# A change to a kernel

A Trainium2 kernel in raw Bass. Each change is traced through the code before it is run; then its result is given, and at the end why.

## The inputs

From the reference program:

~~~python
D_MODEL = 1024
BATCH = 1
SEQ = 256
DEPTH = 1
D_MIX = D_MODEL
D_A = D_MIX // 2
D_B = D_MIX - D_A
N_HEADS_A = 8
HEAD_DIM_A = D_A // N_HEADS_A
N_GROUPS_B = 8
GROUP_DIM_B = D_B // N_GROUPS_B
CHUNK = 128
CONV_WIDTH = 31
D_IN = 2 * D_A + 2 * D_B
D_FF = -(-8 * D_MODEL // (3 * 256)) * 256
N_MOD = 6
EPS = 1e-6
CHUNK_2 = 64
MIX_WIDTH = D_MODEL
POOL_WIDTH = MIX_WIDTH // 2
POOL_WINDOWS = (2, 4, 8, 16)
POOL_GROUP = POOL_WIDTH // len(POOL_WINDOWS)
ATTN_HEADS = 8
HEAD_DIM = (MIX_WIDTH - POOL_WIDTH) // ATTN_HEADS
ATTN_WIDTH = ATTN_HEADS * HEAD_DIM
IDX_HEADS = 8
IDX_DIM = 64
TOPK_MAX = 256
Q_BLOCK = 128
ROPE_THETA = 10000.0
MEM_TOKENS = 256
MEM_HEADS = 4
MEM_HEAD_DIM = 128
MEM_WIDTH = MEM_HEADS * MEM_HEAD_DIM
N_GROUPS = 4
EXPERTS_PER_GROUP = 8
EXPERT_FF = 256
TOP_K_EXPERTS = 2
OFF_POOL = 0
OFF_Q = OFF_POOL + POOL_WIDTH
OFF_K = OFF_Q + ATTN_WIDTH
OFF_V = OFF_K + ATTN_WIDTH
OFF_QI = OFF_V + ATTN_WIDTH
OFF_KI = OFF_QI + IDX_HEADS * IDX_DIM
def setup_inputs(seed=0):
    out = dict(first_inputs(seed))
    for name, value in second_inputs(seed + 1).items():
        if name != "x":
            out[name + "_2"] = value
    return out
def setup_inputs(seed=0):
    import zlib
    import numpy as np
    out = dict(_drawn_inputs(seed))
    spreads = {}
    factors = {'a_ln_g': 3.538,
     'a_ln_b': 6.143,
     'b_conv_b': 2.86,
     'b_gn_b': 3.435,
     'mix_norm_2': 3.475,
     'pool_scale_2': 3.772,
     'q_norm_2': 8.0,
     'k_norm_2': 8.0,
     'idx_k_norm_2': 3.271,
     'xattn_norm_2': 8.0,
     'mem_norm_2': 8.0,
     'xattn_q_norm_2': 8.0,
     'xattn_k_norm_2': 8.0,
     'ffn_norm_2': 3.016,
     'router_group_b_2': 3.31,
     'router_expert_b_2': 6.293}
    for name, (base, spread) in spreads.items():
        noise = np.random.default_rng([zlib.crc32(name.encode()), seed]).standard_normal(out[name].shape)
        drawn = base * np.exp(spread * noise) if base else spread * noise
        out[name] = __import__('jax').numpy.asarray(drawn.astype(out[name].dtype))
    for name, factor in factors.items():
        out[name] = (out[name] * factor).astype(out[name].dtype)
    return out
~~~

## The kernel

This version passes the check below. Parts that the changes do not touch are left out, as marked.

~~~python
from contextlib import ExitStack
import numpy as np
import concourse.bass as bass
from concourse import mybir
F32 = mybir.dt.float32
F32R = mybir.dt.float32r
ALU = mybir.AluOpType
ACT = mybir.ActivationFunctionType
AX = mybir.AxisListType
P = 128
NT = 2
D = 1024
EPS = 1e-6
TAPS = 31
DFF = 2816
NZ = 2632
SLOTS = 8
UNITS = 3
# ... lines 19 to 22 left out
class Engine:
    def __init__(self, sem):
        self.sem, self.count, self.items = sem, 0, []
    def do(self, fn, *args, after=(), signal=True, **kw):
        if signal:
            self.count += 1
        if len(args) == 1 and isinstance(args[0], ByRound):
            args = args[0].args
        self.items.append((fn, args, kw, flat(after), signal))
        return (self.sem, self.count) if signal else None
    def dma(self, fn, dst, src, sem, after=()):
        self.items.append((fn, (dst, src), {}, flat(after), sem))
    def last(self):
        return (self.sem, self.count)
    def emit_round(self, eng, i, per_round):
        seen = {}
        for fn, args, kw, after, signal in self.items:
            for sem, value in after:
                if seen.get(id(sem), -1) < value:
                    eng.wait_ge(sem, i * per_round[id(sem)] + (value + 1))
                    seen[id(sem)] = value
# ... lines 44 to 46 left out
            if signal is True:
                ins.then_inc(self.sem, 1)
            elif signal:
                ins.then_inc(signal, 16)
    def emit(self, eng):
        seen = {}
        for fn, args, kw, after, signal in self.items:
            for sem, value in after:
                if seen.get(id(sem), 0) < value:
                    eng.wait_ge(sem, value)
                    seen[id(sem)] = value
            ins = fn(*args, **kw)
            if signal is True:
                ins.then_inc(self.sem, 1)
# ... lines 61 to 73 left out
        self.view, self.ready, self.free = view, token, None
def bc(ap, axis, shape):
    return ap.unsqueeze(axis).to_broadcast(shape)
class Unit:
    def __init__(self, chunk, view, last):
        self.chunk, self.view, self.last = chunk, view, last
        self.hi = self.lo = self.ready = None
def build(nc, A, out):
    ctx = ExitStack()
    with ctx:
        def sb(name, shape, dt=F32, where=ctx):
            return where.enter_context(nc.sbuf_tensor(name, shape, dt))
        def sem(name):
            return ctx.enter_context(nc.semaphore(name))
        ring = sb("ring", [P, SLOTS, 2048])
        X = sb("X", [P, NT, D])
        XN = sb("XN", [P, NT, D])
        ident = sb("ident", [P, P])
        ones = sb("ones", [P, P])
        Z = sb("Z", [P, NT, NZ])
        SR = sb("SR", [P, 2, 8, 256])
        QT = sb("QT", [P, 4, 256])
        KT = sb("KT", [P, 4, 256])
        PT = sb("PT", [P, 8, 2, P])
        YT = sb("YT", [P, 8, 256])
        KM = sb("KM", [P, 4, 256])
        VM = sb("VM", [P, NT, 512])
        gcol = sb("gcol", [P, 7, 8])
# ... lines 102 to 105 left out
        ss = sb("ss", [P, NT, 2])
        rs = sb("rs", [P, NT])
        most = sb("most", [P, 1], mybir.dt.int32)
        first = ExitStack()
        AH = sb("AH", [P, 8, 256], F32R, first)
        AL = sb("AL", [P, 8, 256], F32R, first)
# ... lines 112 to 115 left out
        CN = sb("CN", [P, 3, 512], F32, first)
        JK = sb("JK", [P, 512], F32, first)
        KI = XN[:, 1, 0:256]
        cr = sb("cr", [P, 8, 32], F32, first)
        colv = sb("colv", [P, 5, 8], F32, first)
        ccol = sb("ccol", [P, 8], F32, first)
# ... lines 122 to 127 left out
        xqk = sb("xqk", [P, 2], F32, first)
        mst = sb("mst", [P, 16], F32, first)
        ps = [ctx.enter_context(nc.psum_tensor(f"ps{i}", [P, 512], F32)) for i in range(8)]
        pe, v, a, g = (Engine(sem(n)) for n in ("s_pe", "s_dve", "s_act", "s_pool"))
        slots = [ring[:, i, :] for i in range(SLOTS)]
        slot_sem = [sem(f"s_slot{i}") for i in range(16)]
        slot_count = [0] * 16
        slot_last = [None] * 16
        slot_turn = [0]
# ... lines 137 to 144 stand in the diff
            s = slot_turn[0] % len(slots)
            slot_turn[0] += 1
            dmas = [(dst(slots[s]), src) for dst, src in parts]
            slot_count[s] += 16 * len(dmas)
            c = Chunk(slots[s], (slot_sem[s], slot_count[s]))
            stream.append((slot_last[s], dmas, s))
            slot_last[s] = c
            return c
        def kn(k, n):
            return lambda s: s[:, 0:k * n].rearrange("p (k n) -> p k n", k=k)
        def rows8(w, c0, n, k0, nk):
# ... lines 156 to 158 left out
        def half(w, n, kh, rows=rows8):
            return load(rows(w, 512 * n, 512, 4 * kh, 4))
        small = []
        def const(dst, src, s):
            small.append((dst, src, s))
        def vop(fn, *args, after=(), chain=True, **kw):
            own = v.last() if chain and v.count else None
            return v.do(fn, *args, after=[own, after], **kw)
        def aop(fn, *args, after=(), chain=True, **kw):
            own = a.last() if chain and a.count else None
            return a.do(fn, *args, after=[own, after], **kw)
        def gop(fn, *args, after=(), chain=True, **kw):
            own = g.last() if chain and g.count else None
            return g.do(fn, *args, after=[own, after], **kw)
        mm, tr = nc.tensor.matmul, nc.tensor.transpose
# ... lines 174 to 188 stand in the diff
        const(YT[0:8, 4, 0:P], A["a_spatial_b"].rearrange("o h t -> (o h) t"), s_c2)
        const(QT[:, :, :].rearrange("p k n -> p (k n)").rearrange("p (h s) -> p h s", h=8),
              A["a_spatial_w"].rearrange("o h t s -> t (o h) s"), s_c2)
        const(gcol[0:64, 6, :], A["out_norm_a_g"].rearrange("o (p k) -> p (o k)", k=8), s_c2)
        const(gcol[64:128, 6, :], A["out_norm_b_g"].rearrange("o (p k) -> p (o k)", k=8), s_c2)
        C2 = 16 * 7
        for i, n in ((2, "mix_norm_2"), (3, "xattn_norm_2")):
            const(gcol[:, i, :], A[n].rearrange("o (k p) -> p (o k)", p=P), s_c3)
        const(rope[:, 0, :, :], A["cos"].rearrange("(t p) d -> p t d", p=P), s_c3)
        const(rope[:, 1, :, :], A["sin"].rearrange("(t p) d -> p t d", p=P), s_c3)
        for i, n in enumerate(("q_norm_2", "k_norm_2", "idx_k_norm_2")):
            const(hn[:, i, :], A[n].to_broadcast([P, 64]), s_c3)
        const(pscol[:, :], A["pool_scale_2"].rearrange("o (g p) -> p (o g)", p=P), s_c3)
        const(wr[:, :, 0:4], A["router_group_w_2"].rearrange("o (p k) n -> p (o k) n", p=P), s_c3)
        const(wr[:, :, 4:36], A["router_expert_w_2"].rearrange("o (p k) n -> p (o k) n", p=P), s_c3)
# ... lines 204 to 210 stand in the diff
        t_one = gop(nc.gpsimd.memset, ones[:, :], 1.0)
        wsv = QT[:, :, :].rearrange("p k n -> p (k n)").rearrange("p (h s) -> p h s", h=8)
        t_ws = gop(nc.gpsimd.affine_select, out=wsv, in_=wsv, compare_op=ALU.is_ge, fill=0.0, base=0,
                   pattern=[[0, 8], [-1, P]], channel_multiplier=1, after=c2)
        def rstd(dst, src, n, after):
            vop(ts, dst, src, 1.0 / n, EPS, ALU.mult, ALU.add, after=after)
            t = aop(act, dst, dst, ACT.Sqrt, after=v.last(), chain=False)
            return vop(nc.vector.reciprocal, dst, dst, after=t)
        ss_free = [None]
        def squares(t, n, after):
            return aop(act, JK[:, :], X[:, t, 512 * n:512 * n + 512], ACT.Square,
                       accum_out=ss[:, t, n:n + 1], after=[after, ss_free[0]])
# ... lines 223 to 226 left out
        def scaled(ready):
            out_ = []
            for t in range(NT):
                if t:
                    out_.append(aop(act, XN[:, t, :], X[:, t, :], ACT.Copy, scale=rs[:, t:t + 1],
                                    after=[ready], chain=False))
                else:
# ... lines 234 to 240 stand in the diff
                for k in (2 * kk, 2 * kk + 1):
                    for t in range(NT):
                        last = k % 2 == 1 and t == 1
                        tok = pe.do(tr, ps[b][:, (k % 2) * 256 + t * P:(k % 2) * 256 + (t + 1) * P],
                                    src(t)[:, cols(k)], ident[:, :], signal=last,
                                    after=[ready[t] if isinstance(ready, list) else ready, t_id, bank_free[b]])
                jobs.append((kk, b, tok))
            return jobs
        cols128 = lambda k: slice(P * k, P * k + P)
        def turn_out(jobs, dst, scale, shift, after, engine="both"):
            done = {}
            for kk, b, tok in jobs:
                these = []
                for k in (2 * kk, 2 * kk + 1):
                    src = ps[b][:, (k % 2) * 256:(k % 2) * 256 + 256]
                    on_act = engine == "act" or (engine == "both" and kk % 2)
                    w = [tok, after]
                    if on_act:
                        if shift is None:
                            these.append(aop(act, dst[:, k, :], src, ACT.Copy, scale=scale[:, k:k + 1],
                                             after=w, chain=False))
                        else:
                            these.append(aop(act, dst[:, k, :], src, ACT.Identity, scale=scale[:, k:k + 1],
                                             bias=shift[:, k:k + 1], after=w, chain=False))
                    elif shift is None:
                        these.append(vop(ts, dst[:, k, :], src, scale[:, k:k + 1], None, ALU.mult,
                                         after=w, chain=False))
                    else:
                        these.append(vop(ts, dst[:, k, :], src, scale[:, k:k + 1], shift[:, k:k + 1],
                                         ALU.mult, ALU.add, after=w, chain=False))
                bank_free[b] = these
                done[kk] = these
            return done
        op_free = [None]
        def split(src, done, kks=range(4)):
            ready = {}
            for kk in kks:
                ks = slice(2 * kk, 2 * kk + 2)
                t1 = aop(act, AH[:, ks, :], src[:, ks, :], ACT.Copy, after=[done[kk], op_free[0]], chain=False)
                t2 = vop(tt, AL[:, ks, :], src[:, ks, :], AH[:, ks, :].bitcast(F32), ALU.subtract,
                         after=[t1, op_free[0]], chain=False)
                ready[2 * kk] = ready[2 * kk + 1] = [t1, t2]
            return ready
        units = []
        n_split, n_used = [0], [0]
        unit_free = [None] * UNITS
# ... lines 287 to 293 left out
        def ahead(unit, m=UNITS - 1):
            if unit is not None:
                n_used[0] = units.index(unit) + 1
            upto = n_used[0] - 1 + m
            while n_split[0] <= min(upto, len(units) - 1):
                u = units[n_split[0]]
                i = n_split[0] % UNITS
                w = u.view.shape[1]
                u.index = i
                u.hi, u.lo = HI[:, i, 0:w], LO[:, i, 0:w]
                t1 = aop(act, u.hi, u.view, ACT.Copy, after=[u.chunk.ready, unit_free[i]], chain=False)
                u.ready = vop(tt, u.lo, u.view, u.hi.bitcast(F32), ALU.subtract, after=[t1, unit_free[i]],
                              chain=False)
                if u.last:
                    u.chunk.free = u.ready
                n_split[0] += 1
        def exact(dst, lh, ll, rh, rl, start, stop, after, signal=False):
            pe.do(mm, dst, lh, rh, start=start, stop=False, signal=False, after=after)
            pe.do(mm, dst, lh, rl, start=False, stop=False, signal=False)
            return pe.do(mm, dst, ll, rh, start=False, stop=stop, signal=signal)
        def declare(w, ns, rows, nk=8, k0=0):
            out_ = []
            for n in ns:
                us = []
                for kh in range(nk // 4):
                    c = load(rows(w, 512 * n, 512, k0 + 4 * kh, 4))
# ... lines 320 to 326 stand in the diff
                    for t in range(NT):
                        pe.do(mm, ps[bb[t]][:, :], ones[0:1, :], bias.view[0:1, 512 * n:512 * n + 512], start=True,
                              stop=False, signal=False, after=[bias.ready, t_one, bank_free[bb[t]]])
                for i, u in enumerate(us):
                    ahead(u)
                    for t in range(NT):
                        for j in range(2):
# ... lines 334 to 341 left out
                            if t == 0:
                                first_tok = tok
                    unit_free[u.index] = tok
                    if background is not None:
                        next(background, None)
                for t in range(NT):
                    bank_free[bb[t]] = evac(n, t, bb[t], (first_tok, evac_tok)[t])
# ... lines 349 to 404 stand in the diff
                for h in (2 * hh, 2 * hh + 1):
                    for t in range(NT):
                        tok = pe.do(tr, ps[b][:, (h % 2) * 256 + t * P:(h % 2) * 256 + t * P + P],
                                    src[:, t, P * h:P * h + P], ident[:, :], signal=(h % 2 == 1 and t == 1),
                                    after=[ready, bank_free[b]])
# ... lines 410 to 466 stand in the diff
                            ALU.add, after=[t_m1, t_sh1, t_xt], chain=False) for k in (2 * kk, 2 * kk + 1)]
        t_op = split(XT, done)
        BC = XN[:, :, :].rearrange("p t (a n) -> p (t a) n", n=512)
        bcs = []
        for i, n in enumerate(("a_ln_g", "a_ln_b", "b_gn_g", "b_gn_b")):
            bcs.append((BC[:, i, :], A[n].to_broadcast([P, 512]), s_bc))
        t_bc = (s_bc, 64)
        Zf = Z[:, :, :].rearrange("p t n -> p (t n)")
        U = Zf[:, 0:1024].rearrange("p (t n) -> p t n", t=2)
        V = Zf[:, 1024:2048].rearrange("p (t n) -> p t n", t=2)
        Y = Zf[:, 2048:4096].rearrange("p (t n) -> p t n", t=2)
        TM = Zf[:, 4096:5120].rearrange("p (t n) -> p t n", t=2)
        YC = flat2(SR[:, 0, :, :])[:, 0:4 * 286].rearrange("p (c n) -> p c n", c=4)
# ... lines 480 to 483 left out
        for ct in range(4):
            tok = pe.do(tr, ps[b][:, 32 * ct:32 * ct + TAPS], YT[0:TAPS, ct, 0:P], ident[0:TAPS, 0:TAPS],
                        signal=False, after=[c2, t_id, bank_free[b]])
        tok = pe.do(tr, ps[b][:, 128:136], YT[0:8, 4, 0:P], ident[0:8, 0:8])
        t_ytfree = tok
# ... lines 489 to 491 left out
        bank_free[b] = [t_cw, t_bs]
        WT = flat2(KT[:, :, :]).rearrange("p (h s) -> p h s", h=8)
        t_wT = []
        for hh in range(2):
            b = take()
            for h in range(4):
                tok = pe.do(tr, ps[b][:, h * P:(h + 1) * P], wsv[:, 4 * hh + h, :], ident[:, :],
                            signal=(h == 3), after=[t_ws, bank_free[b]])
            t = aop(act, WT[:, 4 * hh:4 * hh + 4, :], ps[b][:, :].rearrange("p (h s) -> p h s", h=4), ACT.Copy,
# ... lines 501 to 530 stand in the diff
                     after=[toks[1, ct], c2], chain=False)
            t2 = vop(stt, YC[:, ct, 30:286], ps[b][:, 0:256], bcol[:, ct:ct + 1], SG[:, ct, :],
# ... lines 533 to 538 stand in the diff
                for ct in range(4):
                    src = YC[:, ct, j:j + 256]
                    if j == 0:
                        prev[ct] = vop(ts, CV[:, ct, :], src, cw[:, ct, 0:1], cw[:, ct, 31:32], ALU.mult, ALU.add,
                                       after=[t_y[ct], t_cw, c2, t_pad], chain=False)
# ... lines 544 to 569 stand in the diff
                ALU.add, after=[tok, t_bs], chain=False)
            bank_free[b] = v.last()
# ... lines 572 to 585 stand in the diff
        tm4 = TM[:, :, :].rearrange("p t (c d) -> p t c d", c=8)
        bbs = []
        for t in range(NT):
            b = take()
            for ct in range(4):
                tok = pe.do(tr, ps[b][:, ct * P:(ct + 1) * P], CV[:, ct, t * P:(t + 1) * P], ident[:, :],
                            signal=(ct == 3), after=[prev, bank_free[b]])
# ... lines 593 to 620 left out
        jobs = turn_in(lambda t: Y[:, t, :], v.last())
        t_op = split(YT, turn_out(jobs, YT, gcol[:, 6, :], None, [c1, c2, t_ytfree]))
# ... lines 623 to 658 left out
        t_xn = scaled([t_r, t_bcfree, g.last()])
# ... lines 660 to 662 left out
        jobs = turn_in(lambda t: XN[:, t, :], t_xn)
        t_op = split(YT, turn_out(jobs, YT, colv[:, 4, :], colv[:, 2, :], [t_m2, t_sh2]))
# ... lines 665 to 680 left out
        for i in range(NPAIR + 1):
            if i < NPAIR:
# ... lines 683 to 690 left out
                bb = [take(range(4)), take(range(4))]
# ... lines 692 to 723 left out
        op_free[0] = tok
# ... lines 725 to 739 left out
        nfg.free = v.last()
# ... lines 741 to 750 left out
        jobs = turn_in(lambda t: X[:, t, :], t_x, cols=cols128)
        t_op = split(YT, turn_out(jobs, YT, gcol[:, 2, :], None, c3))
# ... lines 753 to 760 left out
        CG = RT[:, 0:384].rearrange("p (i t d) -> p i t d", i=3, t=2)
        SN = RT[:, 384:768].rearrange("p (i t d) -> p i t d", i=3, t=2)
# ... lines 763 to 823 left out
        unit_free[u.index] = tok
        bg = chainof(heads(2048, 8, 4, rope[:, 0], rope[:, 1], False),
                     heads(2560, 1, 5, CG[:, 2], SN[:, 2], True), mark("qi", box))
        s_k = declare(w2, [2], rows128)
        project(s_q, t_op, z_out, background=bg)
        for _ in bg:
# ... lines 830 to 834 left out
        bg = chainof(heads(512, 8, 1, CG[:, 0], SN[:, 0], True), mark("q", box))
        s_v = declare(w2, [3], rows128)
        s_u = declare(w2, [0], rows128)
        project(s_k, t_op, z_out, background=bg)
# ... lines 839 to 849 left out
        QI = YT[:, 4:8, :]
        t_qiT = turn_heads(2048, QI, box["qi"])
        b = take()
        for r in range(2):
            for t in range(NT):
                tok = pe.do(tr, ps[b][0:64, 256 * r + P * t:256 * r + P * t + P], Z[:, t, 2560:2624],
                            ident[:, :], signal=(t == 1), after=[box["qi"], bank_free[b]])
        aop(act, KI[0:64, :], ps[b][0:64, 0:256], ACT.Copy, after=tok, chain=False)
# ... lines 858 to 864 stand in the diff
                    h = 4 * quad + 2 * i + par
                    tok = pe.do(mm, ps[bb[par]][:, 256 * i:256 * i + W], lhs[64 * par:64 * par + 64, h // 2, P * t:P * t + P],
                                rhs(par, h, W), start=True, stop=True, after=[ready, bank_free[bb[par]]])
            return bb, tok
        R0 = flat2(SR[:, 1, 0:4, :]).rearrange("p (h n) -> p h n", h=8)
        R1 = PT[:, :, :, :].rearrange("p a b c -> p (a b c)").rearrange("p (h n) -> p h n", h=8)
        t_rel = [None, None]
        for t in range(NT):
            W = P * (t + 1)
            R_ = (R0, R1)[t]
            for quad in range(2):
                bb, tok = pair_scores(t, W, QI, lambda par, h, w: KI[64 * par:64 * par + 64, 0:w], [t_qiT, t_ki], quad)
                for par in range(2):
                    src = ps[bb[par]][:, :].rearrange("p (i n) -> p i n", i=2)[:, :, 0:W]
# ... lines 879 to 881 left out
        def index_scores():
            last = [None, None]
            for h in range(8):
                for t in range(NT):
                    W = P * (t + 1)
# ... lines 887 to 896 left out
            for t in range(NT):
                W = P * (t + 1)
                last[t] = vop(nc.vector.memset, SX[0:64, 0, t, W - 64:W], FILL, after=last[t], chain=False)
            for r in range(8):
                for t in range(NT):
                    W = P * (t + 1)
                    last[t] = vop(nc.vector.max, st[:, 48 + 8 * t:56 + 8 * t], SX[:, 0, t, 0:W], after=last[t],
                                  chain=False)
                for t in range(NT):
                    W = P * (t + 1)
# ... lines 907 to 910 left out
            for t in range(NT):
                W = P * (t + 1)
# ... lines 913 to 915 left out
        bg = chainof(bg, heads(1024, 8, 2, CG[:, 1], SN[:, 1], True), mark("k", box), index_scores())
        project(s_v, t_op, z_out, background=bg)
        project(s_u, t_op, z_out, background=bg)
# ... lines 919 to 921 left out
        s_pool = declare(w_o2, [0, 1], rows128, nk=4)
# ... lines 923 to 925 left out
        bb, tk = [], []
        for gi in range(4):
# ... lines 928 to 935 left out
        pm.free = tok
        for gi in range(4):
# ... lines 938 to 944 left out
        pw.free = tok2
        for _ in range(4):
            next(bg, None)
        t_op = split(YT, pool_done, kks=(0, 1))
        project(s_pool, t_op, added(False), background=bg)
        for _ in bg:
# ... lines 951 to 959 left out
        def softmax_start(t, nh, W, ready):
# ... lines 961 to 963 left out
            for h in range(nh):
                t_e = aop(act, SC_[:, h, 0:W], SC_[:, h, 0:W], ACT.Exp, bias=st[:, o + 8 + h:o + 9 + h],
                          accum_out=st[:, o + 16 + h:o + 17 + h], after=v.last(), chain=False)
            return t_e
        def softmax_end(t, nh, t_e, nk, values, vready, dst, ob, PT_, free):
# ... lines 969 to 972 left out
            for h0 in range(0, nh, per):
# ... lines 974 to 980 left out
                src = ps[b][:, :].rearrange("p (i k n) -> p i k n", i=per, k=nk)
# ... lines 982 to 1029 left out
        t1, t_otr = turn_rows(4, t_o)
        t_op = split(YT, {2: t1, 3: t1}, kks=(2, 3))
        project(s_attn, t_op, added(), k0=4)
# ... lines 1033 to 1036 left out
        jobs = turn_in(lambda t: X[:, t, :], t_x, cols=cols128)
        t_op = split(YT, turn_out(jobs, YT, gcol[:, 3, :], None, c3))
        t_rs = row_scale()
        QS = Z[:, :, 0:512]
# ... lines 1041 to 1051 left out
        t_qk, _ = heads_turned(QS, v.last(), QT, xqk[:, 0:1])
# ... lines 1053 to 1069 left out
        t1, t_otr = turn_rows(0, t_o)
        t_op = split(YT, {0: t1, 1: t1}, kks=(0, 1))
# ... lines 1072 to 1083 left out
        t_xn = scaled([t_r, t_xw, t_otr])
        jobs = turn_in(lambda t: XN[:, t, :], t_xn)
# ... lines 1086 to 1110 left out
        gop(nc.gpsimd.iota, desc, pattern=[[-1, 8]], base=8, channel_multiplier=0,
            allow_small_or_imprecise_dtypes=True, after=[tok, t_xw])
        gop(nc.gpsimd.iota, iot128, pattern=[[1, P]], base=0, channel_multiplier=0,
            allow_small_or_imprecise_dtypes=True)
        gop(nc.gpsimd.memset, tri, 1.0)
        gop(nc.gpsimd.affine_select, out=tri, in_=tri, compare_op=ALU.is_gt, fill=0.0, base=0,
            pattern=[[1, P]], channel_multiplier=-1)
# ... lines 1118 to 1144 left out
        aop(act, w2t, w2t, ACT.Exp, after=v.last())
        vop(ts, w1t, w2t, 1.0, None, ALU.add, after=a.last())
# ... lines 1147 to 1162 left out
        tok = pe.do(mm, ps[b][:, 32:64], ones[:, :], As[:, 0, :], start=False, stop=True)
        pe.do(mm, ps[b][:, 64:96], ones[:, :], As[:, 0, :], start=True, stop=False, signal=False)
        tok = pe.do(mm, ps[b][:, 64:96], ones[:, :], As[:, 1, :], start=False, stop=True)
# ... lines 1166 to 1168 left out
        bank_free[b] = vop(tt, rk, rk, ps[b][:, 0:64].rearrange("p (t e) -> p t e", t=2), ALU.add, after=tok)
# ... lines 1170 to 1286 left out
        W = {}
# ... lines 1288 to 1308 left out
        tok = combine(*pend_c)
# ... lines 1310 to 1315 left out
        lp, lv, la, lg = (Engine(sem(n)) for n in ("r_pe", "r_dve", "r_act", "r_sp"))
        s_w = sem("r_load")
# ... lines 1318 to 1330 left out
        start = [(lp.sem, 0), (lv.sem, 0), (la.sem, 0)]
# ... lines 1332 to 1376 left out
        per_round = {id(lp.sem): lp.count, id(lv.sem): lv.count, id(la.sem): la.count, id(s_w): 48}
        s_out = sem("s_out")
        s_go = sem("s_go")
# ... lines 1380 to 1385 left out
        def _(sp):
            for before, dmas, s in stream:
                for sm, val in flat(before.free) if before else []:
                    sp.wait_ge(sm, val)
                for dst, src in dmas:
                    sp.dma_start(dst, src).then_inc(slot_sem[s], 16)
# ... lines 1392 to 1395 left out
            with sp.If(many > CAP):
                sp.sem_inc(s_go, 1)
                with sp.Fori(0, NEXP) as i:
                    sp.wait_ge(lp.sem, i * lp.count + 1)
                    e = i
                    sp.dma_start(kn(8, 256)(wg_), W_g[bass.ds(e, 1)].rearrange("o (p k) f -> p (o k) f", p=P)).then_inc(s_w, 16)
                    sp.dma_start(kn(8, 256)(wu_), W_u[bass.ds(e, 1)].rearrange("o (p k) f -> p (o k) f", p=P)).then_inc(s_w, 16)
                    sp.dma_start(kn(2, D)(wd_), W_d[bass.ds(e, 1)].rearrange("o (p j) d -> p (o j) d", p=P)).then_inc(s_w, 16)
                sp.wait_ge(lv.sem, NEXP * lv.count + 1)
# ... lines 1405 to 1407 left out
        def _(pool):
            g.emit(pool)
            with pool.If(more(pool) > CAP):
                pool.wait_ge(s_go, 1)
                for sm in (lp.sem, lv.sem, la.sem, s_w):
                    pool.sem_inc(sm, 1)
        @block.scalar
        def _(eng):
            for dst, src, s in small:
                eng.dma_start(dst, src, allow_slow_non_contiguous=True).then_inc(s, 16)
# ... lines 1418 to 1451 left out
def kernel(**inputs):
# ... lines 1453 to 1459 left out
    for name in _INS + sorted(tables):
        arr = _np.ascontiguousarray(inputs[name] if name in inputs else tables[name])
        arrays[f"in_{name}_dram"] = arr
        args[name] = nc.dram_tensor(f"in_{name}_dram", arr.shape, _mybir.dt.from_np(arr.dtype),
# ... lines 1464 to 1472 left out
~~~

## The check

Each version is built for the chip and then run in the instruction-level simulator with its race detector on. The run must end, and the outputs must be finite and agree with the reference within bounds. A version can fail by a data race, a semaphore race, a deadlock, NaN or inf, wrong values, a read of memory that it has not written, or a refusal by the build. The simulator fills memory that was never written with NaN and refuses most reads of bytes that still belong to an earlier tile. The race detector takes semaphore waits and drains, with what follows from them, as order. Queue order serves between TensorE's matmuls and transposes, except in the row-tile case below; on another engine it does not order a compute instruction's write after an earlier compute instruction's read, whatever the distance. It also counts as data races, when nothing orders them, two engines on one PSUM bank and 32-partition quadrant, reads included; two matmuls from different row tiles of one tiling mode into one bank and quadrant; and two Pool instructions in which different Q7 cores both read or both write the same 16 partitions, the cores being counted from each operand's start partition. A wait on an engine's compute instruction covers its earlier compute instructions. Most reads of SBUF or PSUM bytes last written under another tensor's name are refused, padding included.

## Change 1, to the kernel above

~~~diff
--- before.py
+++ after.py
@@ -137,8 +137,9 @@
         stream = []
         bank_free = [None] * 8
         turn = [0]
-        def take(banks=range(8)):
-            banks = list(banks)
+        pool_banks = [list(range(8))]
+        def take(banks=None):
+            banks = list(banks or pool_banks[0])
             turn[0] += 1
             return banks[turn[0] % len(banks)]
         def load(*parts):
@@ -174,15 +175,16 @@
         act = nc.scalar.activation
         tt, ts, stt = nc.vector.tensor_tensor, nc.vector.tensor_scalar, nc.vector.scalar_tensor_tensor
         red, copy = nc.vector.tensor_reduce, nc.vector.tensor_copy
+        s_c0, s_cb, s_cb2 = sem("s_c0"), sem("s_cb"), sem("s_cb2")
         s_c1, s_c2, s_c3, s_bc = sem("s_c1"), sem("s_c2"), sem("s_c3"), sem("s_bc")
         p8 = lambda w: w.rearrange("(p k) -> p k", p=P)
+        const(ccol[:, :], A["c"].rearrange("o (p k) -> p (o k)", p=P), s_c0)
         const(X[:, :, :], A["x"].rearrange("o (t p) d -> p (o t) d", p=P), s_c1)
-        const(ccol[:, :], A["c"].rearrange("o (p k) -> p (o k)", p=P), s_c1)
         for i, n in ((4, "mem_norm_2"), (0, "norm1_g"), (1, "norm2_g"), (5, "ffn_norm_2")):
             const(gcol[:, i, :], p8(A[n].rearrange("o d -> (o d)")), s_c1)
         const(xqk[:, 0:1], A["xattn_q_norm_2"].rearrange("o p -> p o"), s_c1)
         const(xqk[:, 1:2], A["xattn_k_norm_2"].rearrange("o p -> p o"), s_c1)
-        C1 = 16 * 8
+        C1 = 16 * 7
         const(bcol[:, :], A["b_in"][0, 1024:2048].rearrange("(k p) -> p k", p=P), s_c2)
         const(YT[0:TAPS, 0:4, 0:P], A["b_conv_w"].rearrange("o j (c p) -> (o j) c p", p=P), s_c2)
         const(cw[:, :, 31], A["b_conv_b"].rearrange("o (c p) -> p (o c)", p=P), s_c2)
@@ -204,7 +206,12 @@
         const(rb[:, 0:4], A["router_group_b_2"].to_broadcast([P, 4]), s_c3)
         const(rb[:, 4:36], A["router_expert_b_2"].to_broadcast([P, 32]), s_c3)
         C3 = 16 * 12
-        c1, c2, c3 = (s_c1, C1), (s_c2, C2), (s_c3, C3)
+        c0, c1, c2, c3 = (s_c0, 16), (s_c1, C1), (s_c2, C2), (s_c3, C3)
+        t_cn = gop(nc.gpsimd.memset, CN[:, :, :], 0.0)
+        for q in range(3):
+            g.dma(nc.gpsimd.dma_start, CN[0:P:32, q, :],
+                  A["ada_b"][0, 2048 * q:2048 * q + 2048].rearrange("(j n) -> j n", j=4), s_cb, after=t_cn)
+        t_cb = (s_cb, 48)
         gop(nc.gpsimd.memset, ident[:, :], 0.0)
         t_id = gop(nc.gpsimd.affine_select, out=ident[:, :], in_=ident[:, :], compare_op=ALU.not_equal,
                    fill=1.0, base=0, pattern=[[-1, P]], channel_multiplier=1)
@@ -234,7 +241,7 @@
                     out_.append(vop(ts, XN[:, t, :], X[:, t, :], rs[:, t:t + 1], None, ALU.mult, after=ready,
                                     chain=False))
             return out_
-        def turn_in(src, ready, cols=lambda k: slice(k, D, 8), kks=range(4), banks=range(8)):
+        def turn_in(src, ready, cols=lambda k: slice(k, D, 8), kks=range(4), banks=None):
             jobs = []
             for kk in kks:
                 b = take(banks)
@@ -320,7 +327,7 @@
                     us += cut(c, 2048)
                 out_.append((n, us))
             return out_
-        def project(strips, ready, evac, bias=None, background=None, k0=0, banks=range(8)):
+        def project(strips, ready, evac, bias=None, background=None, k0=0, banks=None):
             for n, us in strips:
                 bb = [take(banks), take(banks)]
                 if bias is not None:
@@ -349,56 +356,43 @@
             op_free[0] = tok
             return tok
         flat2 = lambda ap: ap.rearrange("p a b -> p (a b)")
-        cm = load((kn(2, D), A["mem_2"].rearrange("o (t p) d -> p (o t) d", p=P)))
-        w_kv = A["xattn_wkv_2"].rearrange("o k n -> (o k) n")
-        kv_strips = declare(w_kv, [0, 1], rows8)
-        MX = cm.view[:, 0:2048].rearrange("p (t d) -> p t d", t=2)
-        HM = PT[:, :, :, :].rearrange("p a b c -> p (a b c)").rearrange("p (k n) -> p k n", k=8)
-        for t in range(NT):
-            for n in range(2):
-                t_x2 = squares(t, n, c1)
-        for t in range(NT):
-            for n in range(2):
-                aop(act, JK[:, :], MX[:, t, 512 * n:512 * n + 512], ACT.Square,
-                    accum_out=mst[:, 2 * t + n:2 * t + n + 1], after=[cm.ready])
-        vop(tt, rs[:, :], ss[:, :, 0], ss[:, :, 1], ALU.add, after=t_x2)
-        ss_free[0] = v.last()
-        rstd(rs[:, :], rs[:, :], D, None)
-        t_xn = scaled(v.last())
-        m4 = mst[:, 0:4].rearrange("p (t n) -> p t n", t=2)
-        vop(tt, mst[:, 4:6], m4[:, :, 0], m4[:, :, 1], ALU.add, after=a.last())
-        rstd(mst[:, 4:6], mst[:, 4:6], D, None)
-        t_mx = [aop(act, MX[:, 0, :], MX[:, 0, :], ACT.Copy, scale=mst[:, 4:5], after=v.last(), chain=False),
-                vop(ts, MX[:, 1, :], MX[:, 1, :], mst[:, 5:6], None, ALU.mult)]
-        jobs = turn_in(lambda t: MX[:, t, :], t_mx)
-        cm.free = jobs[-1][2]
-        t_mT = split(HM, turn_out(jobs, HM, gcol[:, 4, :], None, c1))
-        KS = Z[:, :, 0:512]
-        ahead(None, 3)
-        def kv_out(n, t, b, tok):
-            if n == 0:
-                for h in range(4):
-                    aop(act, JK[:, P * h:P * h + P], ps[b][:, P * h:P * h + P], ACT.Square,
-                        accum_out=mst[:, 8 + 4 * t + h:9 + 4 * t + h], after=[tok], chain=(h == 0))
-                return aop(act, KS[:, t, :], ps[b][:, :], ACT.Copy, after=tok, chain=False)
-            return aop(act, VM[:, t, :], ps[b][:, :], ACT.Copy, after=tok, chain=False)
-        jobs = turn_in(lambda t: XN[:, t, :], t_xn)
-        XT = SR[:, 0, :, :]
-        t_xt = []
-        for kk, b, tok in jobs:
-            t1 = vop(copy, XT[:, 2 * kk:2 * kk + 2, :], ps[b][:, :].rearrange("p (k n) -> p k n", k=2), after=tok,
-                     chain=False)
-            bank_free[b] = t1
-            t_xt.append(t1)
-        t_xnfree = jobs[-1][2]
-        project(kv_strips[0:1], t_mT, kv_out)
-        rstd(mst[:, 8:16], mst[:, 8:16], P, a.last())
-        for t in range(NT):
-            k3 = KS[:, t, :].rearrange("p (h d) -> p h d", h=4)
-            vop(tt, k3, k3, bc(mst[:, 8 + 4 * t:12 + 4 * t], 2, [P, 4, P]), ALU.mult, chain=(t == 0))
-        t_ks = v.last()
-        project(kv_strips[1:2], t_mT, kv_out)
-        t_vm = a.last()
+        t_sil = aop(act, ccol[:, :], ccol[:, :], ACT.Silu, after=c0)
+        t_cr = vop(copy, cr[:, :, :], bc(ccol[:, :], 2, [P, 8, 32]), after=t_sil)
+        pool_banks[0] = list(range(7))
+        def ada_half(w, q, kh):
+            return (q, kh, [half(w, 4 * q + j, kh) for j in range(4)])
+        def ada(part, dst=None, bias=None):
+            q, kh, cs = part
+            for k in range(4):
+                for j in range(4):
+                    tok = pe.do(mm, ps[7][32 * j:32 * j + 32, :], cr[:, 4 * kh + k, :],
+                                cs[j].view[:, k * 512:(k + 1) * 512], start=(kh == 0 and k == 0),
+                                stop=(kh == 1 and k == 3), signal=(k == 3), after=[t_cr, cs[j].ready, bank_free[7]])
+                    if k == 3:
+                        cs[j].free = tok
+            if kh == 1:
+                bank_free[7] = vop(tt, CN[:, dst, :], ps[7][:, :], CN[:, dst, :], ALU.add, after=[tok, bias],
+                                   chain=False)
+                return bank_free[7]
+        def columns(q, j0, ready, dst, free=None):
+            b = take()
+            for h in range(2):
+                r = 32 * (j0 + h)
+                for k in range(8):
+                    tok = pe.do(mm, ps[b][64 * h:64 * h + 64, k:k + 1], CN[r:r + 1, q, k:512:8],
+                                ones[r:r + 1, 0:1], start=True, stop=True, signal=(k == 7),
+                                after=[ready, t_one, bank_free[b]])
+            t = aop(act, colv[:, dst, :], ps[b][:, 0:8], ACT.Copy, after=[tok, free], chain=False)
+            bank_free[b] = t
+            return t
+        def spread(q, j0, ready, n):
+            b = take()
+            r = 32 * (j0 + n)
+            tok = pe.do(mm, ps[b][:, :], ones[r:r + 1, :], CN[r:r + 1, q, :], start=True, stop=True,
+                        after=[ready, t_one, bank_free[b]])
+            return b, tok
+        def modscale(dst, sc, gi, after):
+            return vop(stt, colv[:, dst, :], colv[:, sc, :], 1.0, gcol[:, gi, :], ALU.add, ALU.mult, after=after)
         def heads_turned(src, ready, dst, scale):
             for hh in range(2):
                 b = take()
@@ -410,57 +404,48 @@
                 bank_free[b] = aop(act, dst[:, 2 * hh:2 * hh + 2, :], ps[b][:, :].rearrange("p (h n) -> p h n", h=2),
                                    ACT.Copy, scale=scale, after=[tok, c3], chain=False)
             return a.last(), tok
-        t_km, t_kst = heads_turned(KS, t_ks, KM, xqk[:, 1:2])
-        t_sil = aop(act, ccol[:, :], ccol[:, :], ACT.Silu, after=c1)
-        t_cr = vop(copy, cr[:, :, :], bc(ccol[:, :], 2, [P, 8, 32]), after=t_sil)
-        def ada_load(w, bias, q):
-            row = load((lambda s: s[0:1, 0:2048], bias[:, 2048 * q:2048 * q + 2048]))
-            return row, [[half(w, 4 * q + j, kh) for j in range(4)] for kh in range(2)]
-        def ada(loaded, dst, dst_free):
-            b = take()
-            row, css = loaded
-            for j in range(4):
-                row.free = pe.do(mm, ps[b][32 * j:32 * j + 32, :], ones[0:1, 0:32], row.view[0:1, 512 * j:512 * j + 512],
-                                 start=True, stop=False, after=[row.ready, t_one, bank_free[b]])
-            for kh in range(2):
-                cs = css[kh]
-                for k in range(4):
-                    for j in range(4):
-                        last = kh == 1 and k == 3
-                        tok = pe.do(mm, ps[b][32 * j:32 * j + 32, :], cr[:, 4 * kh + k, :],
-                                    cs[j].view[:, k * 512:(k + 1) * 512], start=False, stop=last,
-                                    signal=(k == 3), after=[t_cr, cs[j].ready])
-                        if k == 3:
-                            cs[j].free = tok
-            t = aop(act, CN[:, dst, :], ps[b][:, :], ACT.Copy, after=[tok, dst_free], chain=False)
-            bank_free[b] = t
-            return t
-        def columns(q, j0, ready, dst, free=None):
-            b = take()
-            for h in range(2):
-                r = 32 * (j0 + h)
-                for k in range(8):
-                    tok = pe.do(mm, ps[b][64 * h:64 * h + 64, k:k + 1], CN[r:r + 1, q, k:512:8],
-                                ones[r:r + 1, 0:1], start=True, stop=True, signal=(k == 7),
-                                after=[ready, bank_free[b]])
-            t = aop(act, colv[:, dst, :], ps[b][:, 0:8], ACT.Copy, after=[tok, free], chain=False)
-            bank_free[b] = t
-            return t
-        def spread(q, j0, ready, n):
-            b = take()
-            r = 32 * (j0 + n)
-            tok = pe.do(mm, ps[b][:, :], ones[r:r + 1, :], CN[r:r + 1, q, :], start=True, stop=True,
-                        after=[ready, bank_free[b]])
-            return b, tok
-        def modscale(dst, sc, gi, after):
-            return vop(stt, colv[:, dst, :], colv[:, sc, :], 1.0, gcol[:, gi, :], ALU.add, ALU.mult, after=after)
-        t_q0 = ada(ada_load(A["ada_w"], A["ada_b"], 0), 0, None)
+        p1 = ada_half(A["ada_w"], 0, 0)
+        p2 = ada_half(A["ada_w"], 0, 1)
         w_in = A["w_in"].rearrange("o k n -> (o k) n")
+        in_v = declare(w_in, [2], rows8)
+        p3 = ada_half(A["ada_w"], 1, 0)
+        in_g = declare(w_in, [3], rows8)
         brow = load((lambda s: s[0:1, 0:1024], A["b_in"][:, 0:1024]))
-        in_strips = declare(w_in, range(4), rows8)
+        in_u = declare(w_in, [1], rows8)
+        p4 = ada_half(A["ada_w"], 1, 1)
+        cm = load((kn(2, D), A["mem_2"].rearrange("o (t p) d -> p (o t) d", p=P)))
+        brow2 = load((lambda s: s[0:1, 0:1024], A["b_in"][:, 0:1024]))
+        in_w = declare(w_in, [0], rows8)
+        p5 = ada_half(A["ada_w"], 2, 0)
+        w_kv = A["xattn_wkv_2"].rearrange("o k n -> (o k) n")
+        kv_k = declare(w_kv, [0], rows8)
+        p6 = ada_half(A["ada_w"], 2, 1)
+        kv_v = declare(w_kv, [1], rows8)
+        p7 = ada_half(A["ada_f_w"], 0, 0)
+        p8_ = ada_half(A["ada_f_w"], 0, 1)
+        out_strips = declare(A["w_out"].rearrange("o k n -> (o k) n"), [0, 1], rows8)
+        for t in range(NT):
+            for n in range(2):
+                t_x2 = squares(t, n, c1)
+        vop(tt, rs[:, :], ss[:, :, 0], ss[:, :, 1], ALU.add, after=t_x2)
+        ss_free[0] = v.last()
+        rstd(rs[:, :], rs[:, :], D, None)
+        t_xn = scaled(v.last())
+        ada(p1)
+        jobs = turn_in(lambda t: XN[:, t, :], t_xn)
+        XT = SR[:, 0, :, :]
+        t_xt = []
+        for kk, b, tok in jobs:
+            t1 = vop(copy, XT[:, 2 * kk:2 * kk + 2, :], ps[b][:, :].rearrange("p (k n) -> p k n", k=2), after=tok,
+                     chain=False)
+            bank_free[b] = t1
+            t_xt.append(t1)
+        t_xnfree = jobs[-1][2]
+        t_q0 = ada(p2, 0, t_cb)
+        t_sc1 = columns(0, 2, t_q0, 1)
         t_sh1 = columns(0, 0, t_q0, 0)
-        t_sc1 = columns(0, 2, t_q0, 1)
         t_m1 = modscale(4, 1, 0, [t_sc1, c1])
+        ahead(None, 2)
         done = {}
         for kk in range(4):
             done[kk] = [vop(ts, XT[:, k, :], XT[:, k, :], colv[:, 4, k:k + 1], colv[:, 0, k:k + 1], ALU.mult,
@@ -501,30 +486,25 @@
                     after=tok, chain=False)
             bank_free[b] = t
             t_wT.append(t)
-        t_u = {}
-        def in_out(n, t, b, tok):
-            t_u[n, t] = aop(act, (U, V)[n][:, t, :], ps[b][:, :], ACT.Gelu, after=[tok, t_kst], chain=False)
-            return t_u[n, t]
-        project([in_strips[0], in_strips[1]], t_op, in_out, bias=brow)
-        brow.free = op_free[0]
-        for dst, src, s in bcs:
-            a.dma(nc.scalar.dma_start, dst, src, s, after=t_xnfree)
         t_y = []
         bb = [take() for _ in range(4)]
         toks = {}
-        for i, (n, us) in enumerate(in_strips[2:4]):
-            for q, u in enumerate(us):
-                ahead(u)
-                for ct in range(4):
-                    for j in range(2):
-                        k = 2 * q + j
-                        x = slice(512 * j + P * ct, 512 * j + P * ct + P)
-                        tok = exact(ps[bb[ct]][:, 256 * i:256 * i + 256], u.hi[:, x], u.lo[:, x], AH[:, k, :],
-                                    AL[:, k, :], k == 0, k == 7, [t_op[k], u.ready, bank_free[bb[ct]]],
-                                    signal=(j == 1))
-                    toks[i, ct] = tok
-                unit_free[u.index] = tok
-        op_free[0] = tok
+        def by_channel(strips, i):
+            for n, us in strips:
+                for q, u in enumerate(us):
+                    ahead(u)
+                    for ct in range(4):
+                        for j in range(2):
+                            k = 2 * q + j
+                            x = slice(512 * j + P * ct, 512 * j + P * ct + P)
+                            tok = exact(ps[bb[ct]][:, 256 * i:256 * i + 256], u.hi[:, x], u.lo[:, x], AH[:, k, :],
+                                        AL[:, k, :], k == 0, k == 7, [t_op[k], u.ready, bank_free[bb[ct]]],
+                                        signal=(j == 1))
+                        toks[i, ct] = tok
+                    unit_free[u.index] = tok
+        by_channel(in_v, 0)
+        ada(p3)
+        by_channel(in_g, 1)
         for ct in range(4):
             b = bb[ct]
             t1 = aop(act, SG[:, ct, :], ps[b][:, 256:512], ACT.Sigmoid, bias=bcol[:, 4 + ct:5 + ct],
@@ -533,6 +513,8 @@
                      ALU.add, ALU.mult, after=[t1, c2, t_pad], chain=False)
             bank_free[b] = [t1, t2]
             t_y.append(t2)
+        for dst, src, s in bcs:
+            a.dma(nc.scalar.dma_start, dst, src, s, after=t_xnfree)
         prev = [None] * 4
         def taps(lo, hi):
             for j in range(lo, hi):
@@ -544,26 +526,57 @@
                     else:
                         prev[ct] = vop(stt, CV[:, ct, :], src, cw[:, ct, j:j + 1], CV[:, ct, :], ALU.mult, ALU.add,
                                        after=prev[ct], chain=False)
+        def tap_steps(n):
+            for j in range(0, TAPS, n):
+                taps(j, min(j + n, TAPS))
+                yield
+        t_u = {}
+        def in_out(n, t, b, tok):
+            t_u[n, t] = aop(act, (U, V)[n][:, t, :], ps[b][:, :], ACT.Gelu, after=[tok], chain=False)
+            return t_u[n, t]
+        bg = tap_steps(2)
+        project(in_u, t_op, in_out, bias=brow, background=bg)
+        brow.free = op_free[0]
+        t_q1 = ada(p4, 1, t_cb)
         for t in range(NT):
             vop(nc.vector.bn_stats, st[:, 8 + 6 * t:14 + 6 * t], V[:, t, :], after=t_u[1, t], chain=False)
         for t in range(NT):
             vop(nc.vector.bn_aggr, st[:, 20 + 2 * t:22 + 2 * t], st[:, 8 + 6 * t:14 + 6 * t], chain=(t == 0))
         vop(ts, st[:, 24:26], st[:, 21:24:2], 1.0, EPS, ALU.mult, ALU.add)
         t1 = aop(act, st[:, 24:26], st[:, 24:26], ACT.Sqrt, after=v.last(), chain=False)
-        taps(0, 3)
+        next(bg)
         vop(nc.vector.reciprocal, st[:, 24:26], st[:, 24:26], after=t1)
-        t_mix = []
+        t_v = []
         for t in range(NT):
             vop(ts, V[:, t, :], V[:, t, :], st[:, 20 + 2 * t:21 + 2 * t], st[:, 24 + t:25 + t],
                 ALU.subtract, ALU.mult, chain=(t == 0))
             gop(nc.gpsimd.tensor_tensor, V[:, t, :], V[:, t, :], BC[:, 0, :], ALU.mult, after=[v.last(), t_bc])
-            t_v = gop(nc.gpsimd.tensor_tensor, V[:, t, :], V[:, t, :], BC[:, 1, :], ALU.add)
+            t_v.append(gop(nc.gpsimd.tensor_tensor, V[:, t, :], V[:, t, :], BC[:, 1, :], ALU.add))
+        MX = cm.view[:, 0:2048].rearrange("p (t d) -> p t d", t=2)
+        HM = PT[:, :, :, :].rearrange("p a b c -> p (a b c)").rearrange("p (k n) -> p k n", k=8)
+        for t in range(NT):
+            for n in range(2):
+                aop(act, JK[:, :], MX[:, t, 512 * n:512 * n + 512], ACT.Square,
+                    accum_out=mst[:, 2 * t + n:2 * t + n + 1], after=[cm.ready])
+        m4 = mst[:, 0:4].rearrange("p (t n) -> p t n", t=2)
+        vop(tt, mst[:, 4:6], m4[:, :, 0], m4[:, :, 1], ALU.add, after=a.last())
+        rstd(mst[:, 4:6], mst[:, 4:6], D, None)
+        t_mx = [aop(act, MX[:, t, :], MX[:, t, :], ACT.Copy, scale=mst[:, 4 + t:5 + t], after=v.last(), chain=False)
+                for t in range(NT)]
+        project(in_w, t_op, in_out, bias=brow2, background=bg)
+        brow2.free = op_free[0]
+        jobs = turn_in(lambda t: MX[:, t, :], t_mx)
+        cm.free = jobs[-1][2]
+        t_mT = split(HM, turn_out(jobs, HM, gcol[:, 4, :], None, c1, engine="act"))
+        ada(p5)
+        t_mix = []
+        for t in range(NT):
             b = take()
             for h in range(8):
                 tok = pe.do(mm, ps[b][:, 64 * h:64 * h + 64], WT[:, h, :], V[:, t, 64 * h:64 * h + 64],
-                            start=True, stop=True, signal=(h == 7), after=[t_v, t_wT, bank_free[b]])
+                            start=True, stop=True, signal=(h == 7), after=[t_v[t], t_wT, bank_free[b]])
             t_mix.append((b, tok))
-        taps(3, 14)
+        next(bg)
         for t, (b, tok) in enumerate(t_mix):
             y3 = Y[:, t, 0:512].rearrange("p (h d) -> p h d", h=8)
             vop(tt, y3, ps[b][:, :].rearrange("p (h d) -> p h d", h=8), bc(bs[:, :], 2, [P, 8, 64]),
@@ -572,14 +585,32 @@
             gop(nc.gpsimd.tensor_tensor, Y[:, t, 0:512], Y[:, t, 0:512], U[:, t, :], ALU.mult,
                 after=[v.last(), t_u[0, t]])
             aop(act, JK[:, :], Y[:, t, 0:512], ACT.Square, accum_out=st2[:, t:t + 1], after=g.last())
-        taps(14, TAPS)
-        l1 = ada_load(A["ada_w"], A["ada_b"], 1)
-        t_q1 = ada(l1, 1, None)
-        t_q2 = ada(ada_load(A["ada_w"], A["ada_b"], 2), 2, None)
+        KS = flat2(YT[:, 0:4, :]).rearrange("p (t n) -> p t n", t=2)
+        def kv_out(n, t, b, tok):
+            if n == 0:
+                for h in range(4):
+                    aop(act, JK[:, P * h:P * h + P], ps[b][:, P * h:P * h + P], ACT.Square,
+                        accum_out=mst[:, 8 + 4 * t + h:9 + 4 * t + h], after=[tok], chain=(h == 0))
+                return aop(act, KS[:, t, :], ps[b][:, :], ACT.Copy, after=[tok, t_ytfree], chain=False)
+            return aop(act, VM[:, t, :], ps[b][:, :], ACT.Copy, after=tok, chain=False)
+        project(kv_k, t_mT, kv_out, background=bg)
+        t_q2 = ada(p6, 2, t_cb)
+        rstd(mst[:, 8:16], mst[:, 8:16], P, a.last())
+        for t in range(NT):
+            k3 = KS[:, t, :].rearrange("p (h d) -> p h d", h=4)
+            vop(tt, k3, k3, bc(mst[:, 8 + 4 * t:12 + 4 * t], 2, [P, 4, P]), ALU.mult, chain=(t == 0))
+        t_ks = v.last()
+        project(kv_v, t_mT, kv_out, background=bg)
+        for _ in bg:
+            pass
+        t_vm = a.last()
+        t_km, t_kst = heads_turned(KS, t_ks, KM, xqk[:, 1:2])
+        a.dma(nc.scalar.dma_start, CN[0:P:32, 0, :], A["ada_f_b"][0, 0:2048].rearrange("(j n) -> j n", j=4), s_cb2,
+              after=[t_sh1, t_sc1])
+        ada(p7)
         t_sh2 = columns(1, 2, t_q1, 2)
         t_sc2 = columns(2, 0, t_q2, 3)
-        t_q3 = ada(ada_load(A["ada_f_w"], A["ada_f_b"], 0), 0, [t_sh1, t_sc1])
-        out_strips = declare(A["w_out"].rearrange("o k n -> (o k) n"), [0, 1], rows8)
+        t_q3 = ada(p8_, 0, (s_cb2, 16))
         sg_ = st[:, 32:48].rearrange("p (t c) -> p t c", t=2)
         sv_ = st[:, 48:64].rearrange("p (t c) -> p t c", t=2)
         yb4 = Y[:, :, 512:1024].rearrange("p t (c d) -> p t c d", c=8)
@@ -858,7 +889,7 @@
         t_ki = aop(act, KI[64:128, :], ps[b][0:64, 256:512], ACT.Copy, after=tok, chain=False)
         bank_free[b] = t_ki
         SX = XN[:, 0, :].rearrange("p (a t n) -> p a t n", a=2, t=2)
-        def pair_scores(t, W, lhs, rhs, ready, quad, banks=range(8)):
+        def pair_scores(t, W, lhs, rhs, ready, quad, banks=None):
             bb = [take(banks), take(banks)]
             for i in range(2):
                 for par in range(2):
~~~

### Trace

1. Hunks in order.
- `take`: default banks come from `pool_banks[0]`.
- Constants: semaphores `s_c0`, `s_cb`, `s_cb2`; `ccol` moves to `s_c0`; `C1` becomes 112; Pool memset of `CN` plus three DMAs into rows 0, 32, 64, 96.
- `turn_in`, `project`, `pair_scores`: bank default None.
- Middle: memory work moves later; `ada` splits into halves on `ps[7]`; every load is reordered on the 8 ring slots.
- Projection: `by_channel`, taps as background, `in_out` loses `t_kst`, `brow2` is new.
- `HM` is filled during the convolution; `KS` moves from `Z` to `YT[:, 0:4]`; `CN[0:P:32, 0, :]` is reloaded by the ACT queue.

2. Counts. `s_c1` now carries X, four `gcol` rows and two `xqk`: 7 DMAs, 112 = `C1`. `s_c2` prints bcol, YT, cw, YT, QT and two gcol: 7. `s_cb` gets 3 x 16 = 48 = `t_cb`, waited only at its full total. `s_c0` and `s_cb2` take one DMA each, 16. All closed.

3. Who writes `CN` first? `t_cn` memsets all 128 partitions, each DMA has `after=t_cn`, and the DVE add waits `[tok, bias]` with bias (s_cb,48), so memset, DMA and add are ordered. The add has one PSUM input and one SBUF input, which is legal for VectorE. A DMA may stride partitions in dim 0, and both sides are [4,512]. The Trainium skill puts the SBUF partition rule on dim 0, which is where this step sits.

4. Second use of `CN[:, 0, :]`: the ACT-queue DMA waits `[t_sh1, t_sc1]`, whose copies follow the PE reads of `CN`, themselves after `t_q0`. `ada(p8_, 0, (s_cb2, 16))` adds afterwards. Rows other than 0, 32, 64, 96 hold finite sums from the first add, and `columns` and `spread` read only `r = 32 * (j0 + h)` or its like. Closed.

5. Accumulation in `ps[7]`. Does anything clear its bits between halves? `pool_banks[0] = list(range(7))` is set before the first take, so p1/p2, p3/p4, p5/p6 and p7/p8_ own the bank. `start=(kh == 0 and k == 0)` opens four groups, one per quadrant; the Trainium skill's PSUM page makes the zero region bank x written quadrants, so the four do not clear each other. p3 starts after `bank_free[7]` = `t_q0`, p5 after `t_q1`, p7 after `t_q2`. Closed.

6. Ring slots: p1 0-3; p2 4-7; in_v 0,1; p3 2-5; in_g 6,7; brow 0; in_u 1,2; p4 3-6; cm 7; brow2 0; in_w 1,2; p5 3-6; kv_k 7,0; p6 1-4; kv_v 5,6; p7 7,0,1,2; p8_ 3-6; out_strips 7,0,1,2. SP loads strictly in that order, so each `ahead` may block ACT and DVE on a late load. A strip is 4 units of two 512-column tiles: in_v 0-3, in_g 4-7, in_u 8-11, in_w 12-15, kv_k 16-19, kv_v 20-23, out 24 onward. `ahead(u)` splits up to index + 2.

7. First cycle suspicion: `ahead(u10)` splits unit 12 (in_w), loaded after brow2, which waits `brow.free`, the last matmul of unit 11. Unit 11 was split in `ahead(u9)`, so PE runs units 10 and 11 with ACT blocked, and the load follows. The banks of that strip were free at its start. No cycle.

8. Second: `ahead(u14)` splits unit 16 (kv_k, slot 7), whose load waits `cm.free`, the last MX transpose, placed after project(in_w). Units 14 and 15 were split by `ahead(u13)`. The transposes need `t_mx`, issued on ACT before that project, and free banks. Turns: XN 1-4, columns 5-6, conv constants 7 (assuming one take, as the use of `b` shows), WT 8-9, `bb` 10-13, in_u 14-15, in_w 16-17, MX 18-21. Mod 7, MX takes 4, 5, 6, 0. Banks 4-6 were freed by sigmoid and `t_y`, bank 0 by in_u's Gelu, all issued before the block. Banks 2 and 3, whose evacuation sits behind the blocked split, are not taken. PE proceeds.

9. Third: `ahead(u22)` splits unit 24 (out_strips, slot 7), waiting p7's first free, a matmul after project(kv_v) and `heads_turned`. Units 22 and 23 are already split; p8_ in slots 5,6 needs only units 21 and 23 ready. `heads_turned` (turns 28, 29: banks 0, 1) needs `t_ks`, issued on DVE before project(kv_v), MX's last evacuation and mix's first, all earlier. `ada(p7)` needs `t_q2`, also before. The `CN` DMA stands behind the split on ACT, but only p8_'s add needs it. No cycle.

10. Is the background generator short? `tap_steps(2)` has 16 steps: in_u 4, bare next 5, in_w 9, bare next 10, kv_k 14, kv_v 16. The bare calls never hit exhaustion. Each tap waits `prev[ct]`.

11. `KS` in `YT`. The ACT copy waits `t_ytfree`, the PE token after the `YT` transposes. DVE scaling follows `rstd(..., a.last())`, which covers both copies. The later `turn_out` into `YT` waits a PE token later than the `KS` transposes; a wait on a PE instruction covers earlier ones. Neither `U` nor `V` overlaps `KS`, so dropping `t_kst` loses no edge.

12. Memory operand: the MX squares wait `cm.ready`; the in-place copies wait `v.last()`, which follows a wait on the squares. `split(HM)` waits `op_free[0]`, the end of in_w, so AH/AL are not overwritten under the earlier strips; by_channel reads precede it on PE.

13. `HM` occupies `PT` while `CV` is live. Its definition is in a left-out line, so an overlap there cannot be excluded. `YC` is in `SR[:, 0]`; the printed lines place nothing of the convolution in `PT`.

14. `BC` DMAs into `XN` wait `t_xnfree`; Pool reads wait `t_bc` = 64 for four DMAs. `mix` waits `t_v[t]` per tile, the last Pool write of that V tile. `V` statistics wait `t_u[1, t]`, from the n = 1 strip; brow's columns 512:1024 match it, and brow2's 0:512 match n = 0. `columns` and `spread` now wait `t_one` themselves, since no earlier PE use covers them.

15. `ahead(None, 2)` splits units 0 and 1, slot 0, after p1's first chunk is freed by `ada(p1)`, which is already queued on PE. `xqk` in `heads_turned` waits c3 only, yet ACT has waited `c1` in `squares`. Closed.

16. Weighing: the riskiest new access is the split of unit 16 into a chunk held back by `cm.free`, closed by banks 4, 5, 6, 0 being free earlier and units 14 and 15 being ready. The residue is the unseen placement of `CV` against `PT`. No printed line yields a race, cycle or wrong value; a pass is forecast.

Verdict before the run: it passes the check (chance of passing: 80 in 100).

### Result

The version passed the check.

## Why change 1 passed

A near version failed with a data race:

~~~text
RaceCondition: Single-core race (core 0)
READ(ones) without proper synchronization with prior op WRITE(ones) which is Pool instruction #12, but this READ is only synchronized with Pool instructions through #11.
Prior Instruction I-516 :  PL Memset wait:S[s_pool]>=3 out=[dt.float32@ones_set:[[128, 128], [1, 128]]] mode=Const constant=1065353216  update:S[s_pool]++1
Current Instruction I-3581 :  PE Matmult wait:S[s_dve]>=10 out=[dt.float32@ps5_set:[[512, 64], [1, 1]]] in=[dt.float32@ones_set+8192:[[128, 1], [1, 1]], dt.float32@CN_set+98304:[[1536, 1], [8, 64]]] start_tensor_calc=True stop_tensor_calc=True tile_size=(32, 64) tile_position=(64, 0) 
~~~

From that version to this one:

~~~diff
--- before.py
+++ after.py
@@ -382,5 +382,5 @@
                     tok = pe.do(mm, ps[b][64 * h:64 * h + 64, k:k + 1], CN[r:r + 1, q, k:512:8],
                                 ones[r:r + 1, 0:1], start=True, stop=True, signal=(k == 7),
-                                after=[ready, bank_free[b]])
+                                after=[ready, t_one, bank_free[b]])
             t = aop(act, colv[:, dst, :], ps[b][:, 0:8], ACT.Copy, after=[tok, free], chain=False)
             bank_free[b] = t
@@ -390,5 +390,5 @@
             r = 32 * (j0 + n)
             tok = pe.do(mm, ps[b][:, :], ones[r:r + 1, :], CN[r:r + 1, q, :], start=True, stop=True,
-                        after=[ready, bank_free[b]])
+                        after=[ready, t_one, bank_free[b]])
             return b, tok
         def modscale(dst, sc, gi, after):
@@ -415,4 +415,5 @@
         p4 = ada_half(A["ada_w"], 1, 1)
         cm = load((kn(2, D), A["mem_2"].rearrange("o (t p) d -> p (o t) d", p=P)))
+        brow2 = load((lambda s: s[0:1, 0:1024], A["b_in"][:, 0:1024]))
         in_w = declare(w_in, [0], rows8)
         p5 = ada_half(A["ada_w"], 2, 0)
@@ -442,10 +443,4 @@
         t_xnfree = jobs[-1][2]
         t_q0 = ada(p2, 0, t_cb)
-        def spread(q, j0, ready, n):
-            b = take()
-            r = 32 * (j0 + n)
-            tok = pe.do(mm, ps[b][:, :], ones[r:r + 1, :], CN[r:r + 1, q, :], start=True, stop=True,
-                        after=[ready, bank_free[b]])
-            return b, tok
         t_sc1 = columns(0, 2, t_q0, 1)
         t_sh1 = columns(0, 0, t_q0, 0)
@@ -542,4 +537,5 @@
         bg = tap_steps(2)
         project(in_u, t_op, in_out, bias=brow, background=bg)
+        brow.free = op_free[0]
         t_q1 = ada(p4, 1, t_cb)
         for t in range(NT):
@@ -568,6 +564,6 @@
         t_mx = [aop(act, MX[:, t, :], MX[:, t, :], ACT.Copy, scale=mst[:, 4 + t:5 + t], after=v.last(), chain=False)
                 for t in range(NT)]
-        project(in_w, t_op, in_out, bias=brow, background=bg)
-        brow.free = op_free[0]
+        project(in_w, t_op, in_out, bias=brow2, background=bg)
+        brow2.free = op_free[0]
         jobs = turn_in(lambda t: MX[:, t, :], t_mx)
         cm.free = jobs[-1][2]
~~~

The easiest place to break was the first read of `ones` on the TensorE queue. Before the change, `columns` waited only `[ready, bank_free[b]]`, yet was safe: the old `ada` opened with matmuls on `ones[0:1, 0:32]` that waited `t_one`. The new `ada` takes its bias by DMA into `CN` and reads no `ones`, so that cover is gone. The line that replaces it is `after=[ready, t_one, bank_free[b]]`.

The near version lacks it. The message's read is `columns(0, 2, t_q0, 1)`: `ones_set+8192` is row 64 of 128 floats, `CN_set+98304` is row 64 of 1536, and turn 5 of 7 banks is `ps5`. The only wait printed on it is `s_dve`, and PE had Pool order only through #11, while the memset is #12. The deciding rule, from the check and the message, is that a cross-engine read needs a wait covering the write.

The near version also reused `brow` for `in_w` and set `brow.free` only afterwards. Without `brow2`, `in_w` loads into slots 0 and 1, so its slot 0 load would wait for a matmul that needs that load. That is likely a deadlock, not run, hidden behind the race. Here `brow2` and the `brow.free` after `in_u` break it.

On a chip. No chip run of this version is shown, and a pass in the simulator leaves that open.

The trace in hindsight. Step 14 decided it: `columns` waits `t_one` itself. Step 7 closed the `brow` cycle by the reload into slot 0.

Step 14 is false in one part, "`columns` and `spread` ... no earlier PE use covers them": no `spread` call is printed before the first `columns`, whose `t_one` wait then covers later PE reads, so this holds for `columns` only.

The slot list, the units, the turns (MX in banks 4, 5, 6, 0; `heads_turned` in 0, 1) and the 16 tap steps recount correctly, and the message's `ps5` agrees with turn 5. Step 8 assumed one take in left-out lines. Step 13 left open where `CV` lies against `PT`; the pass settles that doubt for the check.

To carry over. When a rewrite removes the first consumer that waited for a constant written by another engine, find the new first reader on that queue and check that it waits itself; when loads are reordered on a ring, check that no slot's next load waits for work that needs that load.
